# First adaLN modulation group computed straight into feature-on-partition layout, in place of the row matmul and selector fold

A Trainium2 kernel in Tile, reviewed for correctness before it was run.

## The reference

~~~python
import jax, jax.numpy as jnp
from jax import lax
import numpy as np
D_MODEL = 1024
BATCH = 1
SEQ = 128
DEPTH = 1
DEC_BATCH = 1
DEC_SEQ = 512
PAST_LEN = 128
GRID_W = 64
HEAD_DIM = 64
ATTN_DIM = D_MODEL // 2
N_HEADS = ATTN_DIM // HEAD_DIM
N_KV = 2
KV_GROUP = N_HEADS // N_KV
KV_DIM = N_KV * HEAD_DIM
CONV_DIM = D_MODEL - ATTN_DIM
CONV_WIDTH = 3
D_FF = -(-(8 * D_MODEL) // (3 * 256)) * 256
IN_DIM = ATTN_DIM + 2 * KV_DIM + 3 * CONV_DIM
ROT_PAIRS = HEAD_DIM // 4
ROPE_THETA = 10000.0
Q_BLOCK = 128
RMS_EPS = 1e-6
kernel_name = "hymba_diffusion_prefix_step"
def _rms(x, g):
    xf = x.astype(jnp.float32)
    y = xf * lax.rsqrt(jnp.mean(xf * xf, axis=-1, keepdims=True) + RMS_EPS)
    return (y * g.astype(jnp.float32)).astype(x.dtype)
def _axial_rope_tables(n_tokens, dtype):
    rows = n_tokens // GRID_W
    row = jnp.repeat(jnp.arange(rows, dtype=jnp.float32), GRID_W)
    col = jnp.tile(jnp.arange(GRID_W, dtype=jnp.float32), rows)
    inv = 1.0 / (ROPE_THETA ** (jnp.arange(ROT_PAIRS, dtype=jnp.float32) / ROT_PAIRS))
    ang = jnp.stack([row[:, None] * inv, col[:, None] * inv], axis=1)
    return jnp.cos(ang).astype(dtype), jnp.sin(ang).astype(dtype)
def _apply_rope(x, cos, sin):
    b, s, h, _ = x.shape
    xr = x.reshape(b, s, h, 2, 2, ROT_PAIRS)
    x1, x2 = xr[..., 0, :], xr[..., 1, :]
    c = cos[None, :, None]
    sn = sin[None, :, None]
    out = jnp.stack([x1 * c - x2 * sn, x1 * sn + x2 * c], axis=-2)
    return out.reshape(b, s, h, HEAD_DIM)
def _block_attention(q, k, v):
    b, s = q.shape[:2]
    nb = s // Q_BLOCK
    qb = q.reshape(b, nb, Q_BLOCK, N_KV, KV_GROUP, HEAD_DIM).transpose(1, 0, 2, 3, 4, 5)
    scale = HEAD_DIM ** -0.5
    def one_block(qblk):
        sc = jnp.einsum("bqkgd,btkd->bkgqt", qblk, k).astype(jnp.float32) * scale
        p = jax.nn.softmax(sc, axis=-1).astype(v.dtype)
        return jnp.einsum("bkgqt,btkd->bqkgd", p, v)
    out = lax.map(one_block, qb)
    return out.transpose(1, 0, 2, 3, 4, 5).reshape(b, s, ATTN_DIM)
def _short_conv(u, w):
    up = jnp.pad(u, ((0, 0), (1, 1), (0, 0)))
    return w[0] * up[:, :-2] + w[1] * up[:, 1:-1] + w[2] * up[:, 2:]
def _mixer(h, rope, ctx_k, ctx_v, w_in, q_norm, k_norm, conv_w, attn_out_norm, conv_out_norm, w_out):
    b, s, _ = h.shape
    proj = h @ w_in
    q, k, v, gb, gc, u = jnp.split(
        proj, np.cumsum([ATTN_DIM, KV_DIM, KV_DIM, CONV_DIM, CONV_DIM]).tolist(), axis=-1)
    q = _rms(q.reshape(b, s, N_HEADS, HEAD_DIM), q_norm)
    k = _rms(k.reshape(b, s, N_KV, HEAD_DIM), k_norm)
    v = v.reshape(b, s, N_KV, HEAD_DIM)
    if rope is None:
        attn = _block_attention(q, k, v)
    else:
        cos, sin = rope
        q_r = _apply_rope(q, cos, sin)
        k_r = _apply_rope(k, cos, sin)
        k_all = jnp.concatenate([ctx_k, k_r], axis=1)
        v_all = jnp.concatenate([ctx_v, v], axis=1)
        attn = _block_attention(q_r, k_all, v_all)
    y_conv = gb * _short_conv(gc * u, conv_w)
    merged = jnp.concatenate([_rms(attn, attn_out_norm), _rms(y_conv, conv_out_norm)], axis=-1)
    return merged @ w_out, k, v
def _layer(x, cond, rope, ctx_k, ctx_v, norm_mix, norm_ffn, w_ada, b_ada, w_in, q_norm, k_norm,
           conv_w, attn_out_norm, conv_out_norm, w_out, w_gate_up, w_down):
    mod = (jax.nn.silu(cond) @ w_ada + b_ada)[:, None, :]
    sh1, sc1, g1, sh2, sc2, g2 = jnp.split(mod, 6, axis=-1)
    h = _rms(x, norm_mix) * (1 + sc1) + sh1
    mix, k, v = _mixer(h, rope, ctx_k, ctx_v, w_in, q_norm, k_norm, conv_w,
                       attn_out_norm, conv_out_norm, w_out)
    x = x + g1 * mix
    h2 = _rms(x, norm_ffn) * (1 + sc2) + sh2
    gate, up = jnp.split(h2 @ w_gate_up, 2, axis=-1)
    x = x + g2 * ((jax.nn.silu(gate) * up) @ w_down)
    return x, k, v
def setup_inputs(seed: int = 0) -> dict:
    key = jax.random.key(seed)
    ks = jax.random.split(key, 20)
    f = jnp.float32
    nrm = lambda k, shape, s: jax.random.normal(k, shape, f) * s
    return {
        "x_prompt": nrm(ks[0], (BATCH, SEQ, D_MODEL), 1.0),
        "x_sample": nrm(ks[1], (DEC_BATCH, DEC_SEQ, D_MODEL), 1.0),
        "c": nrm(ks[2], (DEC_BATCH, D_MODEL), 1.0),
        "cache_k": nrm(ks[3], (DEC_BATCH, DEPTH, PAST_LEN, N_KV, HEAD_DIM), 1.0),
        "cache_v": nrm(ks[4], (DEC_BATCH, DEPTH, PAST_LEN, N_KV, HEAD_DIM), 1.0),
        "c_ctx": nrm(ks[5], (D_MODEL,), 1.0),
        "norm_mix": 1.0 + nrm(ks[6], (DEPTH, D_MODEL), 0.02),
        "norm_ffn": 1.0 + nrm(ks[7], (DEPTH, D_MODEL), 0.02),
        "w_ada": nrm(ks[8], (DEPTH, D_MODEL, 6 * D_MODEL), 0.5 * D_MODEL ** -0.5),
        "b_ada": nrm(ks[9], (DEPTH, 6 * D_MODEL), 0.02),
        "w_in": nrm(ks[10], (DEPTH, D_MODEL, IN_DIM), D_MODEL ** -0.5),
        "q_norm": 1.0 + nrm(ks[11], (DEPTH, HEAD_DIM), 0.02),
        "k_norm": 1.0 + nrm(ks[12], (DEPTH, HEAD_DIM), 0.02),
        "conv_w": nrm(ks[13], (DEPTH, CONV_WIDTH, CONV_DIM), CONV_WIDTH ** -0.5),
        "attn_out_norm": 1.0 + nrm(ks[14], (DEPTH, ATTN_DIM), 0.02),
        "conv_out_norm": 1.0 + nrm(ks[15], (DEPTH, CONV_DIM), 0.02),
        "w_out": nrm(ks[16], (DEPTH, D_MODEL, D_MODEL), D_MODEL ** -0.5),
        "w_gate_up": nrm(ks[17], (DEPTH, D_MODEL, 2 * D_FF), D_MODEL ** -0.5),
        "w_down": nrm(ks[18], (DEPTH, D_FF, D_MODEL), D_FF ** -0.5),
    }
def reference(x_prompt, x_sample, c, cache_k, cache_v, c_ctx, norm_mix, norm_ffn, w_ada, b_ada,
              w_in, q_norm, k_norm, conv_w, attn_out_norm, conv_out_norm, w_out, w_gate_up, w_down):
    rope = _axial_rope_tables(x_sample.shape[1], x_sample.dtype)
    cond_ctx = c_ctx[None, :]
    xp = x_prompt
    xs = x_sample
    new_k, new_v = [], []
    for l in range(DEPTH):
        params = (norm_mix[l], norm_ffn[l], w_ada[l], b_ada[l], w_in[l], q_norm[l], k_norm[l],
                  conv_w[l], attn_out_norm[l], conv_out_norm[l], w_out[l], w_gate_up[l], w_down[l])
        xp, k_l, v_l = _layer(xp, cond_ctx, None, None, None, *params)
        new_k.append(k_l)
        new_v.append(v_l)
        xs, _, _ = _layer(xs, c, rope, cache_k[:, l], cache_v[:, l], *params)
    ctx_k = jnp.stack(new_k, axis=1)
    ctx_v = jnp.stack(new_v, axis=1)
    return (xp, xs, ctx_k, ctx_v)
_drawn_inputs = setup_inputs
def setup_inputs(seed=0):
    import zlib
    import numpy as np
    out = dict(_drawn_inputs(seed))
    spreads = {}
    factors = {'norm_mix': 2.856,
     'norm_ffn': 8.0,
     'q_norm': 8.0,
     'k_norm': 3.159,
     'attn_out_norm': 8.0,
     'conv_out_norm': 8.0}
    for name, (base, spread) in spreads.items():
        noise = np.random.default_rng([zlib.crc32(name.encode()), seed]).standard_normal(out[name].shape)
        drawn = base * np.exp(spread * noise) if base else spread * noise
        out[name] = __import__('jax').numpy.asarray(drawn.astype(out[name].dtype))
    for name, factor in factors.items():
        out[name] = (out[name] * factor).astype(out[name].dtype)
    return out
~~~

## The kernel before

This version passed the check below.

Parts that the change does not touch are left out, as marked.

~~~python
import itertools
from contextlib import ExitStack
import concourse.bass as bass
import concourse.tile as tile
from concourse import mybir
from concourse.masks import make_identity
from concourse._compat import with_exitstack
F32 = mybir.dt.float32
F32R = mybir.dt.float32r
AF = mybir.ActivationFunctionType
ALU = mybir.AluOpType
AX = mybir.AxisListType
P = 128
D = 1024
KD = D // P
NL = 4
NT = 5
TOK = NT * P
CTX = 4
HD = 64
NH = 8
NKV = 2
GRP = NH // NKV
DFF = 2816
NF = DFF // P
HALF = TOK // 2
NKEY = 640
EPS = 1e-6
CG = 32
SOQ = [0, -300, -300, -300]
P1SEQ = 'm a 0 1 2 3 4 h'
WSP = [0, 2, 3, 6, 7]
P1PRE = 'r0 s0 r1 s1 x10 x00 x01 r3 e00 r2 s2 x11 e01 v0 a0 e10 s3 x20 m0 x21 w0 e11 h00 r4 e20 x30 s4 e30 e21 x31 h01 e31 q01 q00 a1 x40 x41 e40 q02 h02 m1 e41 h12 c0 q04 h13 q03'
XB = 3
XTE = [1, 0, 0, 1, 1, 1, 0, 1, 1, 0]
SEQ = ('c0 k1 q4 k4 C0 F1 k0 K4 Q4 q0 a0 k2 a1 t0 K0 k3 K1 t1 o0 F1 F1 F1 Q0 K2 K3 o1 S0.0 F1 F1 S0.1 F1 '
# ... lines 37 to 46 left out
GB = 6
SOP = [20, 0]
SOF = 0
MXP = 40
PB0 = ('A1', 2, 2)
PB1 = ('A2', 1, 2)
CPP = 50
GSP = 30
GSN = -100
BSE = 60
AOP = 9
NPLAIN = 2
DTM = 3
OLAG = 3
LSTEP = 1
AD = 3
RLA = 7
RLB = 13
G2S = [None, None, None, None, (3, 0), (3, 2), (3, 4), (3, 6)]
G2O = [None, (4, 3)]
SL = [4, 1, 2, 1]
FE = 4
FS = [(0, 0), (0, 1), (0, 2), (0, 3)]
LP = 7
QEV = '00001'
PPO = ''
RSP = 0
CRP = '0e'
PX = 0
DSI = 0
PT = 2
PRB = 4
PHB = 2
XP = 50
XPL = 400
TAT = (0, 1)
AWB = 4
ESP = 420
ADF = [0, 4, 4, 8, 8, 12, 16, 20, 24, 28, 28, 28, 28, 28]
G2R = (1,)
G2P = (4, 9)
RK = (4, 6)
H2D = [(4, 2), (4, 3), (4, 6), (4, 7)]
AO = 6
SOON = 560
SOW = -410
NA = [0, 1]
QTB = 3
WFB = 3
WHB = 4
AHEAD = 3
OSQ = 2
AFB = 4
LOADS = 'x x x x A w A A x A A A w w A A w w A A w'
ADG = [[0], [1, 2], [3, 4], [5, 6], [7]]
O_Q, O_K, O_GB, O_GC, O_U = 0, 512, 768, 1280, 1792
def build(ctx, tc, x_prompt, x_sample, c, cache_k, cache_v, c_ctx, norm_mix, norm_ffn, w_ada, b_ada,
          w_in, q_norm, k_norm, conv_w, attn_out_norm, conv_out_norm, w_out, w_gate_up, w_down,
          rope_c, rope_s, o_prompt, o_sample, o_k, o_v):
    nc = tc.nc
    act, dve, pool, pe, sp = nc.scalar, nc.vector, nc.gpsimd, nc.tensor, nc.sync
    pools = {}
    where = {}
    def open_pool(name, side, names):
        g = tc.tile_pool(name=name, bufs=1, side=side, reuse_waits="tile")
# ... lines 112 to 114 left out
    def open_psum(name, bufs):
        g = tc.tile_pool(name=name, bufs=1, space=bass.MemoryType.PSUM, reuse_waits="tile")
# ... lines 117 to 124 left out
    def T(tag, shape, dt=F32, bufs=1):
        seq[0] += 1
        return pools[where.get(tag, "A")][1].tile(list(shape), dt, tag=tag, bufs=bufs, name=f"{tag}_{seq[0]}")
    def PB(shape=(P, 512), dt=F32, tag="t"):
        seq[0] += 1
        if kept.get(tag):
# ... lines 131 to 134 left out
            w = w[:, :n] if tag != "s" else w
            if tag != "s" and len(shape) > 2:
                names = "abc"[:len(shape) - 1]
                w = w.rearrange("p (" + " ".join(names) + ") -> p " + " ".join(names), **dict(zip(names, shape[1:])))
            return w
        return pools["psum"][1].tile(list(shape), dt, tag=tag, bufs=pbufs[tag], name=f"p{tag}_{seq[0]}")
    def PS2():
        return PB((P, 2, 512), tag="s")
    def T2(shape, dt=F32):
        return T("t2", shape, dt, 2)
# ... lines 145 to 151 left out
    def mm3(out, lh, ll, rh, rl, start, stop, more=False):
        pe.matmul(out, lh, rh, start=start, stop=False, skip_group_check=more)
        pe.matmul(out, lh, rl, start=False, stop=False, skip_group_check=more)
        pe.matmul(out, ll, rh, start=False, stop=stop, skip_group_check=more)
    def rstd_of(ss, n, scale, extra=None, tag="rs"):
        w = ss.shape[1]
# ... lines 158 to 203 left out
    def load(e, later=False):
# ... lines 205 to 208 left out
        a, b = src.shape[1], src.shape[2]
        wf = T("aw", (P, a, b), F32, AWB) if ring == "a" else T("wf", (P, a, b), F32, WFB)
        sp.dma_start(wf, src)
        if ring in "af":
            e[5] = wf
            return
        if later:
            deferred.append((e, wf))
            return
        load_split(e, wf)
    deferred = []
    in_pre = [False]
    def load_split(e, wf):
        key, src, ph, ring, gain, _ = e
        a, b = src.shape[1], src.shape[2]
        wh = T(ring + "h", (P, a, b), F32R, WHB)
        wl = T(ring + "l", (P, a, b), F32R, WHB)
        if gain is None:
            with early(SOQ[key[1]] if key[0] == 'q' else SOW):
                split(wh, wl, wf)
        else:
            for i in range(a):
                g = vec[:, gain + i:gain + i + 1]
                act.activation(wh[:, i], wf[:, i], AF.Copy, scale=g)
                dve.scalar_tensor_tensor(wl[:, i], wf[:, i], g, f32(wh[:, i]), ALU.mult, ALU.subtract)
        e[5] = (wh, wl)
    def load_next(later=False):
        load(order[stream_at[0]], later)
        stream_at[0] += 1
    def W(key):
        p = place[key]
        while not in_pre[0] and stream_at[0] < len(order):
            nxt = order[stream_at[0]][0][0]
            far = p + 1
            while order[p][0][0] == "conv" and far < len(order) and order[far][0][0] == "ada":
                far += 1
            ahead = max(AHEAD, far - p) if order[p][0][0] == "conv" and nxt in ("conv", "ada") else AO if nxt == "o" else AOP if nxt in ("g", "u", "op") else AHEAD
            if stream_at[0] > p + ahead or order[stream_at[0]][2] > phase[0]:
                break
            load_next()
        assert order[p][5] is not None, key
        return order[p][5]
    V_MIX, V_FFN, V_AON, V_CON, V_CW = 48, 56, 64, 68, 72
    ADA = [(5, 0), (2, 0), (2, 1), (3, 0), (3, 1), (4, 0), (4, 1)]
    CONV = [(off, ct) for ct in range(4) for off in (O_GC, O_U, O_GB)]
    for j in range(4):
        plan(("q", j), wi[:, 2 * j:2 * j + 2, O_Q:O_Q + 512])
    for h in range(2):
        plan(("kv", h), wi[:, 4 * h:4 * h + 4, O_K:O_K + 256])
    ada_steps = [(sec, j, h) for sec, j in ADA for h in range(4)]
    for n, (off, ct) in enumerate(CONV + [(None, 0)]):
        if off is not None:
            plan(("conv", off, ct), wi[:, :, off + ct * P:off + (ct + 1) * P])
        for sec, j, h in ada_steps[ADF[n]:ADF[n + 1]]:
            col = sec * D + j * 512
            plan(("ada", sec, j, h), wa[:, 2 * h:2 * h + 2, col:col + 512], 1, "a")
    for j in range(2):
        for kp in range(4):
            plan(("o", j, kp), wo[:, 2 * kp:2 * kp + 2, j * 512:(j + 1) * 512], 2 * j, "w", V_AON + 2 * kp)
    PLAIN, PRODS = ("A11", "A12", "A21", "A22"), ("A11", "S1", "S2", "A12", "S3", "S4", "A22")
    def plan_raw(f, x, ph=3):
        col = f * P + (DFF if x == "u" else 0)
        plan((x, f), wg[:, :, col:col + P], ph, "f")
    def plan_ops(f, names, ph=3):
        for x in names:
            plan(("op", f, x), None, ph, "op")
    for f in range(NF):
        ph = 2 if f < NPLAIN else 3
        plan_raw(f, "g", ph)
        plan_raw(f, "u", ph)
        plan_ops(f, PLAIN if f < NPLAIN else PRODS, ph)
    crow = T("crow", (16, P))
    sp.dma_start(crow[0:8, :], c[0].rearrange("(r q) -> r q", q=P))
    sp.dma_start(crow[8:16, :], c_ctx.rearrange("(r q) -> r q", q=P))
    ada1_order = [(g, h) for g in range(len(ADG)) for h in range(2)]
    ada1 = {}
    def ada1_next():
        g, h = ada1_order.pop(0)
        k0, n = ADG[g][0], len(ADG[g])
        wf = T("af", (P, 4, 2, n * P), F32, AFB)
        for i, sec in enumerate((1, 0)):
            sp.dma_start(wf[:, :, i], wa[:, 4 * h:4 * h + 4, sec * D + k0 * P:sec * D + (k0 + n) * P])
        ada1.setdefault(g, []).append(wf)
    identr = T("identr", (P, P), F32R)
    ident = T("ident", (P, P))
    make_identity(nc, ident)
    warm = T("warm", (P, 1))
    dve.memset(warm, 0.0)
    act.activation(warm, warm, AF.Silu)
    T("gap_a", (P, 8))
    cp = T("cp", (P, KD, CG))
    pool.memset(cp, 0.0)
    rows, rows2 = T("rows", (64, P)), T("rows2", (20, P))
    pool.dma_start(rows[0:48, :], b_ada[0].rearrange("(r q) -> r q", q=P))
    pool.dma_start(rows[48:56, :], norm_mix[0].rearrange("(r q) -> r q", q=P))
    pool.dma_start(rows[56:64, :], norm_ffn[0].rearrange("(r q) -> r q", q=P))
    xs = []
    def x_load():
        xt = T("x", (P, D), F32, NT)
        sp.dma_start(xt, x_dram[len(xs)])
        xs.append(xt)
    feed_order = LOADS.split()
    used_a = [0]
    def feed():
        while feed_order:
            x = feed_order[0]
            if x == "A" and 2 * len(ADG) - len(ada1_order) - used_a[0] >= AFB or x == "w" and len(deferred) >= WFB:
                break
            feed_order.pop(0)
            if x == "A":
                ada1_next()
            elif x == "w":
                load_next(True)
            else:
                x_load()
    feed()
    ones = T("ones", (P, P), F32R)
    dve.memset(f32(ones), 1.0)
    T("gap_b", (P, 8))
    neghalf = T("neghalf", (P, 16))
    dve.memset(neghalf, -0.5)
    act.activation(crow, crow, AF.Silu)
    cps = PB((P, 16))
    pe.transpose(cps, crow, ident[:16, :16])
    cs = T("cs", (P, KD, 2))
    dve.tensor_copy(cs, cps.rearrange("p (c k) -> p k c", c=2))
    dve.tensor_copy(cp[:, :, 0:2], cs)
    sel = T("sel", (P, CG))
    dve.tensor_reduce(sel, ident.rearrange("p (g c) -> p c g", c=CG), AX.X, ALU.add)
    T("selT", (P, 2, P))
    def cond_mm(out, k, w):
        g = k % 4
        pe.matmul(out[CG * g:CG * (g + 1)], cp[:, k], w, start=(k < 4), stop=(k >= KD - 4), skip_group_check=True)
    vec = T("vec", (P, 84))
    nb = T("nb", (P, 2, KD))
    def vec_do():
        vps = PB((P, 64))
        pe.transpose(vps, rows, ident[:64, :64])
        dve.tensor_copy(vec[:, 0:64], vps)
        for i, (bo, no) in enumerate(((8, V_MIX), (32, V_FFN))):
            dve.scalar_tensor_tensor(nb[:, i], vec[:, bo:bo + KD], 1.0, vec[:, no:no + KD], ALU.add, ALU.mult)
    modA = [T(f"modA{i}", (P, KD, 2)) for i in range(2)]
    modB = [T(f"modB{i}", (P, KD, 2)) for i in range(2)]
    def mod_evict(i, f0, n, ps_sc, ps_sh):
        no = (V_MIX, V_FFN)[i]
        bo = (0, 24)[i]
        if ps_sc is not None:
            tmp = T("modt" if phase[0] else "modt0", (P, n, 2), F32, 2)
            dve.tensor_tensor(tmp, ps_sc, vec[:, no + f0:no + f0 + n].unsqueeze(2).to_broadcast([P, n, 2]), ALU.mult)
            dve.tensor_tensor(modA[i][:, f0:f0 + n, :], tmp,
                              nb[:, i, f0:f0 + n].unsqueeze(2).to_broadcast([P, n, 2]), ALU.add)
        if ps_sh is not None:
            dve.tensor_tensor(modB[i][:, f0:f0 + n, :], ps_sh,
                              vec[:, bo + f0:bo + f0 + n].unsqueeze(2).to_broadcast([P, n, 2]), ALU.add)
    hH = [T(f"hH{k}", (P, TOK), F32R) for k in range(KD)]
    hL = [T(f"hL{k}", (P, TOK), F32R) for k in range(KD)]
    res1 = {}
    def ada1_mm(g):
        assert len(ada1.get(g, ())) == 2, g
        n = 2 * P * len(ADG[g])
        rp = PB((P, 512), tag="c")[:, :n]
        for h, wf in enumerate(ada1[g]):
            for i in range(4):
                cond_mm(rp, 4 * h + i, wf[:, i].rearrange("p a b -> p (a b)"))
        res = T("res", (P, 512), F32, 1)[:, :n]
        dve.tensor_copy(res, rp)
        used_a[0] += 2
        feed()
        for i, k in enumerate(ADG[g]):
            res1[k] = [res[:, (a * len(ADG[g]) + i) * P:][:, :P] for a in range(2)]
    def ada1_mod(k):
        mp = PB((P, 2, 1, 2))
        for i in range(2):
            pe.matmul(mp[:, i, 0], res1[k][i], sel[:, 0:2], start=True, stop=True)
        mod_evict(0, k, 1, mp[:, 0], mp[:, 1])
    xT = T("xT", (P, KD, TOK))
    xps = {}
    def x_turn(t, i):
        if i == 0:
            both = PS2() if t < XB else None
            xps[t] = [both[:, a] if t < XB else PB() for a in range(2)]
        for k in range(4):
            pe.transpose(xps[t][i][:, k * P:(k + 1) * P], xs[t][:, (4 * i + k) * P:(4 * i + k + 1) * P], ident)
    def x_evict(t, i):
        dst, src = xT[:, 4 * i:4 * i + 4, t * P:(t + 1) * P], xps[t][i].rearrange("p (k q) -> p k q", q=P)
        if XTE[2 * t + i] == 0:
            act.activation(dst, src, AF.Copy)
        else:
            dve.tensor_copy(dst, src)
    hF, hdone = {}, {}
    def h_do(k, part):
        if k not in hF:
            hF[k] = T("hF", (P, TOK), F32, 2)
        s = (slice(0, 256), slice(256, 512), slice(512, TOK), slice(0, 512))[part]
        cc = int(part == 2)
        a, b = modA[0][:, k, cc:cc + 1], modB[0][:, k, cc:cc + 1]
        if cc == 0:
            act.activation(hF[k][:, s], xT[:, k, s], AF.Identity, bias=b, scale=a)
        else:
            dve.tensor_scalar(hF[k][:, s], xT[:, k, s], a, b, ALU.mult, ALU.add)
        hdone.setdefault(k, []).append(part)
        if k == 0:
            split(hH[k][:, s], hL[k][:, s], hF[k][:, s])
        elif set(hdone[k]) in ({0, 1, 2}, {2, 3}):
            split(hH[k], hL[k], hF[k])
    pe_order = tc.manual_schedule(engines={mybir.EngineType.PE})
    pe_order.__enter__()
    xr = {}
    def x_norm(t):
        junk = T2((P, D), mybir.dt.bfloat16)
        ss = T("ss", (P, 1), F32, 6)
        act.activation(junk, xs[t], AF.Square, accum_out=ss)
        xr[t] = rstd_of(ss, 1, 1.0 / D)
    def x_scale(t):
        dve.tensor_scalar_mul(xs[t], xs[t], xr[t])
    def late_consts(_):
        dve.tensor_copy(identr, ident)
    qacc = []
    def q_mm(k, t):
        if not qacc:
            qa, qb = PS2(), PS2()
            qacc.extend([qa[:, 0], qa[:, 1], qb[:, 0], qb[:, 1], PB(tag="c")])
        wh, wl = W(("q", k // 2))
        s = slice(t * P, (t + 1) * P)
        mm3(qacc[t], hH[k][:, s], hL[k][:, s], wh[:, k % 2], wl[:, k % 2], k == 0, k == KD - 1)
    def vec2_do():
        vps = PB((P, 20))
        pe.transpose(vps, rows2, ident[:20, :20])
        dve.tensor_copy(vec[:, 64:84], vps)
    gain_rows = {nm: T("gn" + nm, (P, HD)) for nm in "qk"}
    def rows2_load():
        for nm, g in (("q", q_norm), ("k", k_norm)):
            sp.dma_start(gain_rows[nm], g[0].partition_broadcast(P))
        sp.dma_start(rows2[0:4, :], attn_out_norm[0].rearrange("(r q) -> r q", q=P))
        sp.dma_start(rows2[4:8, :], conv_out_norm[0].rearrange("(r q) -> r q", q=P))
        sp.dma_start(rows2[8:20, :], conv_w[0].rearrange("w (r q) -> (w r) q", q=P))
    steps = {"r": x_norm, "c": late_consts, "w": lambda i: load_split(*deferred.pop(0)), "p": lambda i: rows2_load(), "s": x_scale, "v": lambda i: (vec_do, vec2_do)[i](), "m": ada1_mod, "a": ada1_mm}
    pre_order = tc.manual_schedule(engines={mybir.EngineType.DVE, mybir.EngineType.Activation, mybir.EngineType.Pool})
    pre_order.__enter__()
    in_pre[0] = True
    for x in P1PRE.split():
        k = int(x[1])
        if x[0] in "hxe":
            {"h": h_do, "x": x_turn, "e": x_evict}[x[0]](k, int(x[2]))
        elif x[0] == "q":
            q_mm(k, int(x[2]))
        else:
            steps[x[0]](k)
    pre_order.__exit__(None, None, None)
    in_pre[0] = False
    ck = T("ck", (P, NKV, HD))
    sp.dma_start(ck, cache_k[0, 0])
    cv = T("cv", (P, NKV, HD))
    sp.dma_start(cv, cache_v[0, 0])
    rows2_load()
    done = {"a": set(), "m": set(), "h": set(), "q": set()}
    for x in P1PRE.split():
        if x[0] in done:
            done[x[0]].add(int(x[1:2] if x[0] in "am" else x[1:]))
    group = {k: g for g, ks_ in enumerate(ADG) for k in ks_}
    in_pre[0] = True
    for k in range(KD):
        if k in WSP:
            load_split(*deferred.pop(0))
            feed()
        for x in P1SEQ.split():
            if x == "m" and k + 1 < KD and k + 1 not in done["m"]:
                ada1_mod(k + 1)
            elif x == "h" and k + 1 < KD:
                for i in (3, 2):
                    if (k + 1) * 10 + i not in done["h"]:
                        h_do(k + 1, i)
            elif x == "a" and k + 2 < KD and group[k + 2] not in done["a"]:
                done["a"].add(group[k + 2])
                ada1_mm(group[k + 2])
            elif x.isdigit() and k * 10 + int(x) not in done["q"]:
                q_mm(k, int(x))
        if k == RK[1]:
            vec2_do()
    in_pre[0] = False
    assert not feed_order and not deferred
    qraw = [None] * NT
    for t in (CTX, 0, 1, 2, 3):
        qraw[t] = T("of", (P, 512), F32, NT)
        if QEV[t] == '1':
            dve.tensor_copy(qraw[t], qacc[t])
        else:
            act.activation(qraw[t], qacc[t], AF.Copy)
    ident = f32(identr)
    close_pool("B0")
    open_pool("B2", "left", "vt KA KB VS qT pr ph pl osq c25 aw es rh rl")
    phase[0] = 1
# ... lines 501 to 546 left out
    KA = T("KA", (P, NKV, 768), F32R)
    KB = T("KB", (P, NKV, 768), F32R)
    VS = T("VS", (P, 6, NKV, 2, HD), F32R)
# ... lines 550 to 554 left out
    def k_turn(st, kt):
        tp = PB((P, 2, NKV, P), F32R)
        for i in range(2):
            for v in range(NKV):
                pe.transpose(tp[:, i, v], st[:, i, v].rearrange("p a d -> p (a d)"), identr)
        ks = slice(kt * P, (kt + 1) * P)
        act.activation(KA[:, :, ks], f32(tp[:, 0]), AF.Copy)
# ... lines 562 to 564 left out
    def kv_mm(t):
        acc = PB((P, 256), tag="c")
        s = slice(t * P, (t + 1) * P)
        for k in range(KD):
# ... lines 569 to 585 left out
    def q_turn(st):
        q = T("qT", (P, NH, P), F32R, QTB)
        for g in range(2):
            tp = PB((P, 4, P), F32R)
            for h in range(4):
                pe.transpose(tp[:, h], st[:, 4 * g + h].rearrange("p a d -> p (a d)"), identr)
            act.activation(q[:, 4 * g:4 * g + 4], f32(tp), AF.Copy)
        return q
    g1 = [T("g1", (P, D), F32, 2) for _ in range(2)]
    PADW = 644
    yf = T("y", (P, 4, PADW - 2))
    ysum = T("ysum", (P, PADW - 2))
    CH = [(0, 384), (384, 256)]
    PIECES = [(0, slice(0, 384), slice(0, 384), slice(1, 385)),
              (1, slice(0, 128), slice(384, 512), slice(385, 513)),
              (1, slice(128, 256), slice(512, 640), slice(515, 643))]
    def conv_mm(off, ct, out):
        wh, wl = W(("conv", off, ct))
        for c0, n in CH:
            acc = PB((P, 512), tag="c")[:, :n]
            for k in range(KD):
                pe.matmul(acc, wh[:, k], hH[k][:, c0:c0 + n], start=(k == 0), stop=False)
                pe.matmul(acc, wh[:, k], hL[k][:, c0:c0 + n], start=False, stop=False)
                pe.matmul(acc, wl[:, k], hH[k][:, c0:c0 + n], start=False, stop=(k == KD - 1))
                if k in (2, 5):
                    yield
            out.append(acc)
            yield
    def conv_steps(ct):
        gps, ups, bps = [], [], []
        gc = T("c25", (P, PADW), F32, 3)[:, :TOK]
        for i, _ in enumerate(conv_mm(O_GC, ct, gps)):
            if i % 3 == 2:
                c0, n = CH[i // 3]
# ... lines 620 to 623 left out
        for a in (0, 513, 514, 643):
            pool.memset(z[:, a:a + 1], 0.0)
        for i, _ in enumerate(conv_mm(O_U, ct, ups)):
            for j, sc, st, sz in PIECES:
                if i % 3 == 2 and j == i // 3:
                    dve.tensor_tensor(z[:, sz], ups[j][:, sc], gc[:, st], ALU.mult)
            yield
# ... lines 631 to 635 left out
        yield from ada_some(1)
        for i, _ in enumerate(conv_mm(O_GB, ct, bps)):
            for j, sc, st, sz in PIECES:
                if i % 3 == 2 and j == i // 3:
                    s1 = slice(sz.start - 1, sz.stop - 1)
                    dve.tensor_tensor(t1[:, s1], bps[j][:, sc], t1[:, s1], ALU.mult)
# ... lines 642 to 648 left out
    ad_pool = tc.tile_pool(name="ad", bufs=1, space=bass.MemoryType.DRAM)
    adp = ad_pool.__enter__()
    ADW = {2: D, 3: D, 4: D, 5: D // 2}
    a_raw = {sec: adp.tile([P, n], F32, tag=f"ar{sec}", name=f"a_raw{sec}") for sec, n in ADW.items()}
    a_sum = {sec: adp.tile([2, n], F32, tag=f"as{sec}", name=f"a_sum{sec}") for sec, n in ADW.items()}
    g2 = []
    gath, res_of = {}, {}
    def ada_burst(n):
        rp = PB(tag="c")
        for h in range(4):
            w = W(("ada",) + ADA[n] + (h,))
# ... lines 660 to 691 left out
    def ada_mod(sec):
        m = gath[sec][:, 96:112].rearrange("p (c f) -> p f c", c=2)
        for f in (0, 4):
            mod_evict(1, f, 4, *((m[:, f:f + 4], None) if sec == 4 else (None, m[:, f:f + 4])))
    ADA_PLAN = ([("b", 0)], [("s", 0)], [("b", 1), ("l", 5)], [("s", 1), ("r", 5)], [("b", 2)], [("s", 2), ("b", 3)],
                [("s", 3), ("l", 2), ("b", 4)], [("s", 4), ("r", 2), ("b", 5)], [("s", 5), ("f", 2), ("l", 3), ("b", 6)],
# ... lines 698 to 711 left out
    def conv_rms():
        sps = PB((P, NT), tag="c")
        for t in range(NT):
            c0 = t * P + (2 if t == CTX else 0)
            pe.matmul(sps[:, t:t + 1], ysum[:, c0:c0 + P], f32(ones)[:, 0:1], start=True, stop=True)
        r = rstd_of(sps, NT, 1.0 / 512, tag="rB")
        rB[:] = [r[:, t:t + 1] for t in range(NT)]
    filler = itertools.chain(*(conv_steps(ct) for ct in range(4)), ada_some(12))
    NFILL = 85
# ... lines 721 to 731 left out
    def att_s(u, h):
        t, v, p = u[0:3]
        q = qT[t][:, v * GRP + 2 * p + h, :]
        s2 = PS2()
        for i, kk in enumerate((KA, KB)):
            for g in range(2):
                pe.matmul(s2[:, g, :320], q, kk[:, v, P + g * 320:P + (g + 1) * 320], start=(i == 0), stop=(i == 1))
        s_in = s2[:, :, :320]
        nm = T("nm", (P, 1), F32, 4)
        with early(SOON):
            dve.tensor_reduce(nm, s_in, AX.XY, ALU.max, negate=True)
        pr = T("pr", (P, NKEY), F32, PRB)
        sm = T("sm", (P, 1), F32, 4)
# ... lines 745 to 754 left out
    GRPS = [(0, 1), (2, 3), (4,)]
    def att_t(u, g):
        kts = GRPS[g]
        n = len(kts)
        tp = PB((P, n, 2, P))
        for i, kt in enumerate(kts):
            for h in range(2):
                pe.transpose(tp[:, i, h], u[3][h][:, kt * P:(kt + 1) * P], ident)
        ph = T("ph", (P, 2, 2, P), F32R, PHB)[:, :n]
        pl = T("pl", (P, 2, 2, P), F32R, PHB)[:, :n]
# ... lines 765 to 767 left out
    def att_o(u, g):
        t, v, p = u[0:3]
        kts = GRPS[g]
        if g == 0:
            if p == 0:
                oe[t, v] = PB((P, 2, 2, P), tag="o")
        ov = oe[t, v][:, p].rearrange("p a q -> p (a q)")
        last = g == len(GRPS) - 1
        for i, kt in enumerate(kts):
            w = VS[:, kt + 1, v].rearrange("p a d -> p (a d)")
            for n, x in enumerate(u[4][g]):
                pe.matmul(ov, w, x[:, i].rearrange("p a q -> p (a q)"), start=(g == 0 and i == 0 and n == 0),
                          stop=(last and i == len(kts) - 1 and n == 1))
        if not last:
            return
# ... lines 783 to 801 left out
    def ctx_s(v):
        s2 = PS2()
        for h in range(GRP):
            for i, kk in enumerate((KA, KB)):
                pe.matmul(s2[:, h // 2, h % 2 * 256:h % 2 * 256 + 256], qT[CTX][:, v * GRP + h, :], kk[:, v, 0:256],
                          start=(i == 0), stop=(i == 1))
        s3 = s2.rearrange("p a (b k) -> p (a b) k", k=256)[:, :, :P]
        nm, sm, rsm = (T(x + "4", (P, GRP), F32, 2) for x in ("nm", "sm", "rsm"))
        pr = T("pr", (P, NKEY), F32, PRB)[:, :512].rearrange("p (h k) -> p h k", k=P)
        with early(SOON):
            dve.tensor_reduce(nm, s3, AX.X, ALU.max, negate=True)
            for h in range(GRP):
                act.activation(pr[:, h], s3[:, h], AF.Exp, bias=nm[:, h:h + 1], accum_out=sm[:, h:h + 1])
# ... lines 815 to 817 left out
    def ctx_t(v):
        tp = PB((P, GRP, P))
        for h in range(GRP):
            pe.transpose(tp[:, h], cu[v][:, h], ident)
        ph = T("ph", (P, GRP, P), F32R, PHB)
        pl = T("pl", (P, GRP, P), F32R, PHB)
# ... lines 824 to 826 left out
    def ctx_o(v):
        ov = PB((P, 2, 2, P), tag="o")
        w = VS[:, 0, v].rearrange("p a d -> p (a d)")
        for n, x in enumerate(cu[v]):
            pe.matmul(ov.rearrange("p a b q -> p (a b q)"), w, x.rearrange("p h q -> p (h q)"), start=(n == 0), stop=(n == 1))
        att_add(CTX, v, ov)
    def att_rms(t):
        sps = PB((P, 1))
        for p in range(2):
            pe.matmul(sps, osq[t][:, p], f32(ones)[:, 0:1], start=(p == 0), stop=(p == 1))
        rA[t] = rstd_of(sps, 1, 1.0 / 512, tag="rA")
    def unit(t, v, p):
# ... lines 839 to 863 left out
    for x in PPO:
        for _ in range(1):
            kept[x] = [PS2() if x == "s" else PB(tag=x)]
    open_pool("X", "left", "x2 x2n g2 sx")
    open_pool("GT", "left", "gap_g gT")
# ... lines 869 to 875 left out
    LO, HI = slice(0, HALF), slice(HALF, TOK)
    FPOS = [(t + 1) * P for t in range(NL)] + [0]
    x2 = [None] * NT
    x2n = {}
    TORD = [[CTX] + list(range(NL))] * 2
    def h2_turn(t):
        cc = 1 if t == CTX else 0
        for g in range(2):
            tp = PB((P, 4, P))
            for i in range(4):
                k = 4 * g + i
                pe.transpose(tp[:, i], x2n[t][:, k * P:(k + 1) * P], ident)
            for i in range(4):
                k = 4 * g + i
# ... lines 890 to 926 left out
    def g2_step(n):
# ... lines 928 to 931 left out
        for i in range(2):
            k = 2 * kp + i
            for cc in range(2):
                g = g2[cc][:, j * 512:(j + 1) * 512]
                if k == 0:
                    dve.tensor_scalar_mul(g, w[:, i], cs[:, k, cc:cc + 1])
                else:
                    dve.scalar_tensor_tensor(g, w[:, i], cs[:, k, cc:cc + 1], g, ALU.mult, ALU.add)
    g2_hi = []
    def g2_sum():
        for g, h in g2_hi:
            ps = PB()
            pe.matmul(ps, ones, h[:, 0], start=True, stop=False)
            pe.matmul(ps, ones, h[:, 1], start=False, stop=True)
            act.activation(g, ps, AF.Copy)
    def g2_out(j):
# ... lines 948 to 962 left out
        for cc in range(2):
            ps = PB()
            pe.matmul(ps, f32(ones), g2[cc][:, cols], start=True, stop=True)
            dve.tensor_tensor(g2[cc][:, cols], ps, bb, ALU.add)
    b_tile("B21")
    b_tile("B11")
    for j in range(2):
        cols = slice(j * 512, (j + 1) * 512)
        for n, t in enumerate(TORD[j]):
            if ("o", j, n) in G2S:
                g2_step(G2S.index(("o", j, n)))
# ... lines 974 to 976 left out
            c0 = t * P + (2 if t == CTX else 0)
            ms = [mix_ctx if t == CTX else mix_half(of[t]), mix_half(yf[:, :, c0:c0 + P], MXP * (j == 0 and n == 0))]
            ab = PS2()
            for half in range(2):
                for p in range(4):
                    wh, wl = W(("o", j, 2 * half + p // 2))
                    mm3(ab[:, half], ms[half][0][:, p], ms[half][1][:, p], wh[:, p % 2], wl[:, p % 2],
                        p == 0, p == 3)
                    if j == 1 and n >= 2 and (half, p) == TAT:
                        h2_turn(TORD[1][n - 2])
                        if n == 3:
                            b_lo(0, 256)
                        if n == 4:
                            with early(XPL):
                                b_lo(256, HALF)
                if j == 0 and half:
                    next(ada_gen, None)
                if j == 0 and CRP == f"{n}{'me'[half]}":
                    conv_rms()
            if j == 0 and n == 1:
                att_rms(NL - 1)
            if j == 0:
                x2[t] = T("x2", (P, D), F32, NT)
                sp.dma_start(x2[t], x_dram[t])
            with early(XP if j == 0 else XPL):
                m = T("mix", (P, 512), F32, 2)
                act.activation(m, ab[:, 1], AF.Copy, scale=rB[t])
                dve.scalar_tensor_tensor(m, ab[:, 0], rA[t], m, ALU.mult, ALU.add)
                e = pool if j == 0 and n < PX else dve
                e.tensor_tensor(m, m, g1[cc][:, cols], ALU.mult)
                e.tensor_tensor(x2[t][:, cols], m, x2[t][:, cols], ALU.add)
# ... lines 1008 to 1023 left out
    gd_pool = tc.tile_pool(name="gd", bufs=1, space=bass.MemoryType.DRAM)
    gd = gd_pool.__enter__()
    def FB():
        return PB((P, 512), tag="f")
    def prod(out, f, a, b, start=True, stop=True, more=False, hook={}):
        w = W(("op", f, a))
        for k in range(4):
            if k in hook:
                hook[k]()
            mm3(out[:, :HALF], w[:, 0, k], w[:, 1, k], *B[b][k], start and k == 0, stop and k == 3, more)
    def plain(f, bs, toks, between=None):
        ps = [FB(), FB()]
        for x, a in zip(ps, ("A1", "A2")):
            for i in (1, 2):
                hook = {between[0][2]: between[1]} if between and (a, i) == between[0][:2] else {}
                prod(x, f, f"{a}{i}", bs[i - 1], i == 1, i == 2, hook=hook)
        if toks is LO:
# ... lines 1041 to 1054 left out
    def ff_out(f, cu):
# ... lines 1056 to 1079 left out
        d = gd.tile([P, 4096], F32, tag=f"gd{f // 2}", name=f"gd_{f // 2}")
# ... lines 1081 to 1107 left out
    def ff_d(f):
        prod(st[f][0], f, "S2", "T2", start=False, more=True)
        st[f][3] = copy_of("u2", st[f][0])
    def ff_e(f):
        b1, b2, b3, u2, p5 = st[f]
        prod(b2, f, "A12", "B21", start=False, more=True)
        cg, cu = T("cg", (P, TOK), F32, 2), cu_of(f)
        act.activation(cg[:, LO], b2[:, :HALF], AF.Silu)
        prod(b1, f, "S3", "T3", start=False, more=True)
        b4 = preload(b1)
        def high():
# ... lines 1119 to 1121 left out
        if f < NF - 1:
            high()
        prod(b3, f, "S4", "B22", start=False, more=True)
        prod(b4, f, "A22", "T4", start=False, more=True)
        if f < NF - 1:
            low()
# ... lines 1128 to 1162 left out
    NPR = NF // 2
    raws, asrc, ops2 = {}, [0], [0]
    fa = {p: T(f"fa{p}", (P, D)) for p in (8, 9, 7, 0, 1, 2, 3, 4, 5, 6, 10)}
    def raw(q, p):
        x = q[0]
        if (x, p) not in raws:
            raws[x, p] = fa[p] if x == "1" else T("fb", (P, D), F32, NPR)
            if x == "1":
                sp.dma_start(raws[x, p], wd[:, 2 * p])
        if x == "2" and (q, p) not in raws:
            raws[q, p] = None
            c = (int(q[1]) - 1) * 512
# ... lines 1175 to 1177 left out
    SRC = [("wf", 3), ("sx", 2), ("ad", AD)]
    SEQ_A = [t for t, n in SRC for _ in range(n)]
    FIRST_A = ["wf", "wf", "wf", "sx", "sx", "wf", "wf", "wf", "sx", "sx"]
# ... lines 1181 to 1209 left out
    def dmm(ps, l, r, first, last, c0=0, n=512):
        for a, (x, y) in enumerate(((0, 0), (0, 1), (1, 0))):
            for c in range(0, n, 256):
                pe.matmul(ps[:, c:c + 256], l[:, x], r[:, y, c0 + c:c0 + c + 256], start=first and a == 0 and c == 0,
                          stop=last and a == 2, skip_group_check=True)
    def settle(t, c0, ps, extra=None, part=False):
        n = ps.shape[1]
# ... lines 1217 to 1234 left out
    def one_later():
        if later and gone[0] % LSTEP == 0:
            settle(*later.pop(0))
        while outs and outs[0][0] <= gone[0]:
            _, t, cols = outs.pop(0)
            sp.dma_start(o_dram[t][:, cols], x2[t][:, cols])
# ... lines 1241 to 1245 left out
    X, V, CX = [FB(), FB()], [FB(), FB()], [FB(), FB()]
    Y = []
    def tok(n):
        return lambda a, c: a[:, :, n * P:(n + 1) * P]
    STAGES = [("11", ("B11", "B12"), [(X, 0, tok(1), 0, 1, 1), (X, 1, tok(2), 0, 1, 1), (CX, 0, tok(0), 0, 1, 0), (CX, 1, tok(0), 1, 1, 0)]),
# ... lines 1251 to 1260 left out
    def ahead(limit):
        if not made:
            for k in range(3):
                first_a.append(a_read(k, "11"))
        while raw_order and rused[0] < RLA + gone[0] * RLB // 10:
            raw(*raw_order.pop(0))
            rused[0] += 1
# ... lines 1268 to 1282 left out
    SUMS = [(0, SL[0], "T1"), (1, SL[1], "T2"), (3, SL[2], "T3"), (5, SL[3], "T4")]
# ... lines 1284 to 1290 left out
    def last_step():
        try:
            next(last_f)
        except StopIteration:
# ... lines 1295 to 1298 left out
            side.extend(T("gT", (P, 5, 512), F32, 3) for _ in range(3))
    for i, (_, _, jobs) in enumerate(STAGES):
        if i == 3:
            Y.extend((PB(), PB()))
        last = i == len(STAGES) - 1
        cut = NPR - DTM if last else NPR
        for p in range(cut):
# ... lines 1306 to 1309 left out
            for bank, n, fn, o, first, fin, *w in jobs:
                dmm(bank[n][:, w[0]:] if w else bank[n], fn(a, c), bs[o], bool(first) and p == 0, bool(fin) and p == NPR - 1, *w)
            gone[0] += 1
            one_later()
            if late and p == LP:
                late.pop()()
            if (i, p) in G2S:
# ... lines 1317 to 1331 left out
        elif i == 4:
            for n in range(2):
                soon(2 + n, 512, X[n], p5[:, n])
            soon(3, 256, X[1][:, 256:512], None, True)
        elif i == 5:
            for n in range(2):
                soon(n, 512, V[n], u2[:, n])
            soon(CTX, 512, CX[1])
        else:
            ahead(1000)
            for m, (bank, n, fn, o, first, fin, *w) in enumerate(jobs):
                c0, nc = w or (0, 512)
                for p in range(cut, NPR):
# ... lines 1345 to 1354 left out
_INS = ["x_prompt", "x_sample", "c", "cache_k", "cache_v", "c_ctx", "norm_mix", "norm_ffn", "w_ada", "b_ada",
        "w_in", "q_norm", "k_norm", "conv_w", "attn_out_norm", "conv_out_norm", "w_out", "w_gate_up", "w_down"]
_OUTS = [((1, 128, 1024), "float32"), ((1, 512, 1024), "float32"),
         ((1, 1, 128, 2, 64), "float32"), ((1, 1, 128, 2, 64), "float32")]
def _rope_constants():
# ... lines 1360 to 1363 left out
    sin = np.zeros((512, 2, 2, 16), np.float32)
    for a, pos in enumerate((tok // 64, tok % 64)):
        ang = pos.astype(np.float32)[:, None] * inv
        cos[:, a, 0] = cos[:, a, 1] = np.cos(ang)
# ... lines 1368 to 1370 left out
def kernel(**inputs):
# ... lines 1372 to 1383 left out
    for name, a in arrays.items():
        args.append(nc.dram_tensor(name, a.shape, _mybir.dt.from_np(a.dtype), kind="ExternalInput").ap())
    for i, (shape, dtype) in enumerate(_OUTS):
        dt = _mybir.dt.from_np(_np.dtype(dtype))
        args.append(nc.dram_tensor(f"out_{i}_dram", shape, dt, kind="ExternalOutput").ap())
# ... lines 1389 to 1393 left out
~~~

## The change

The first scale and shift group (feature tile 0) sits at the head of the critical path, because the first h tile waits for it. The change multiplies the w_ada blocks, as stationary operand, by the two silu(cond) columns. The result lands directly as [feature, cond] in one PSUM tile, and `mod_evict` reads it from there. This removes the PSUM-to-SBUF copy into `res` and the two `sel` matmuls for that group, while the other groups keep the old path.

~~~diff
--- before.py
+++ after.py
@@ -362,10 +362,23 @@
                               vec[:, bo + f0:bo + f0 + n].unsqueeze(2).to_broadcast([P, n, 2]), ALU.add)
     hH = [T(f"hH{k}", (P, TOK), F32R) for k in range(KD)]
     hL = [T(f"hL{k}", (P, TOK), F32R) for k in range(KD)]
     res1 = {}
+    mod1 = {}
+    def ada1_direct():
+        mp = mod1[0] = PB((P, 2, 1, 2), tag="c")
+        for h, wf in enumerate(ada1[0]):
+            for i in range(2):
+                for k in range(4):
+                    pe.matmul(mp[:, i, 0], wf[:, k, i], cs[:, 4 * h + k], start=(h == 0 and k == 0),
+                              stop=(h == 1 and k == 3), skip_group_check=True)
+        used_a[0] += 2
+        feed()
     def ada1_mm(g):
         assert len(ada1.get(g, ())) == 2, g
+        if g == 0:
+            ada1_direct()
+            return
         n = 2 * P * len(ADG[g])
         rp = PB((P, 512), tag="c")[:, :n]
         for h, wf in enumerate(ada1[g]):
             for i in range(4):
@@ -376,8 +389,11 @@
         feed()
         for i, k in enumerate(ADG[g]):
             res1[k] = [res[:, (a * len(ADG[g]) + i) * P:][:, :P] for a in range(2)]
     def ada1_mod(k):
+        if k in mod1:
+            mod_evict(0, k, 1, mod1[k][:, 0], mod1[k][:, 1])
+            return
         mp = PB((P, 2, 1, 2))
         for i in range(2):
             pe.matmul(mp[:, i, 0], res1[k][i], sel[:, 0:2], start=True, stop=True)
         mod_evict(0, k, 1, mp[:, 0], mp[:, 1])
~~~

## The check

The check is the build for the chip, then a run in the instruction-level simulator with its race detector on. The run must end, and the outputs must be finite and agree with the reference within bounds. The ways it can end:

A. it passes
B. a data race: two accesses to the same memory (SBUF, PSUM or DRAM) that nothing orders, a PSUM bank conflict among them
C. a semaphore race: a wait that different increments can meet, or an increment or clear that is not ordered with a wait and can change what the wait sees
D. deadlock or hang: instructions wait on each other for ever, whether the build finds the cycle, the simulator stops, or the run times out
E. NaN or inf turns up in an output or on the way
F. wrong values: finite, but they differ from the reference by more than the check allows
G. a read of memory that was never written or still holds another tile's data, or an access out of bounds
H. the build refuses the kernel: no space, an operand or instruction that the hardware rules do not allow, or a check of the builder such as low-precision accumulation
I. the chip stops the program with an error

## The review, before the run

**Shapes and operands.** `ADG[0]` is `[0]`, so n = 1 and each `af` tile is (P, 4, 2, 128). `wf[:, k, i]` is [128 contraction, 128 features], and `cs[:, 4 * h + k]` is [128, 2]. `mp[:, i, 0]` is [128, 2], so the product has the right orientation. Half h holds k-tiles 4h to 4h+3, as in the load. i = 0 is section 1 (scale) and i = 1 is section 0 (shift), which matches `mod_evict(0, k, 1, mod1[k][:, 0], mod1[k][:, 1])`. Both operands are fp32, as before. Safe.

**Slots.** `mp` holds a "c" bank from `a0` to `m0`. In `P1PRE` the next "c" requests, the fifth `qacc` bank at `q01` and then `a1`, come after `m0`. The old path already needed the `qacc` bank and the `a1` bank together, so there is no new shortage. Safe.

**Load ring.** `used_a[0] += 2; feed()` runs after all 16 matmuls that read the two `af` tiles have been emitted. The refill therefore waits on those reads. The count is the same 2 per group, so the AFB = 4 limit is unchanged. Safe.

**Skipped state.** `res1[0]` is no longer filled, but `ada1_mod(0)` returns early through `mod1`. `res` is first written at `a1`. `cs` is written before any of this and stays live. Tile orders PE against the DVE eviction through `mp`. Safe.

**PSUM accumulation: the least trusted place.** Both sums, `mp[:, 0, 0]` (columns 0–1) and `mp[:, 1, 0]` (columns 2–3), lie in one bank and cover all four quadrants. The loops run h, then i, then k, with `start=(h == 0 and k == 0)`. The issue order is:

1. h0, i0, k0: start; columns 0–1 overwritten and their bits set. k1 to k3 add.
2. h0, i1, k0: start again, in the same bank and the same quadrants. k1 to k3 add to columns 2–3.
3. h1, i0, k0: no start, onto columns 0–1. k1 to k3 follow.
4. h1, i1, k0 to k3: no start, onto columns 2–3.

The Trainium skill, in "PSUM — Partial Sum Buffer", states that a first-matmul flag clears the written bits over the whole 2 KiB bank on the quadrants written, but not the data. So step 2 clears the bits of columns 0–1 while the i = 0 sum is still open. Step 3's k0 finds them clear and overwrites. The contribution of k-tiles 0 to 3 to the scale is lost. The shift sum survives, since no start follows step 2.

The old code avoided this. `cond_mm` starts four groups in four different quadrants, and the old `ada1_mod` finished each product in a single matmul. `dmm` in the same file shows the bank-wide rule being relied on: it sets start only for `c == 0` and lets columns 256 onward find cleared bits. That version passes, so the simulator follows the rule. `skip_group_check=True` on the new matmuls turns off the group check that might have objected.

**Size of the error.** silu(c) has rms near 0.6 and w_ada has deviation 0.5/32, so the scale has deviation about 0.3. Losing half of its 1024 terms leaves an error of about 0.21 on 128 of 1024 features, for both conditions. `modA[0][:, 0]` is wrong by about 0.21 × norm_mix. That puts roughly 0.21 × sqrt(1/8) ≈ 7% relative error into every projection of h. It reaches `o_k` and `o_v` directly, and then both token outputs. A kernel built on three-term float32r splits is not judged at that tolerance.

**NaN, uninitialised reads and races.** Every column read has been written with finite data. All matmuls are on PE in program order, and the eviction waits for them. Nothing hangs or races.

Starting only at (h0, i0, k0), or putting i outermost so that each sum closes before the next opens, would be correct.

Chances: A 5%, B 1%, C 0.5%, D 1.5%, E 0.5%, F 88%, G 1%, H 2%, I 0.5%.

Forecast: F

## The result

The version gave wrong values.

~~~text
output 0 (1, 128, 1024): relative error 4.118e-01 (under 2e-2 is asked for); farthest at (0, 75, 1017): -71.57760620117188 for 8.56353759765625
output 1 (1, 512, 1024): relative error 4.238e-01 (under 2e-2 is asked for); farthest at (0, 227, 597): 108.10338592529297 for 5.0775227546691895
output 2 (1, 1, 128, 2, 64): relative error 7.318e-02 (under 2e-2 is asked for); farthest at (0, 0, 51, 1, 17): -0.7012220025062561 for 0.3094600737094879
output 3 (1, 1, 128, 2, 64): relative error 7.330e-02 (under 2e-2 is asked for); farthest at (0, 0, 124, 1, 21): 2.0311594009399414 for 0.7161755561828613
~~~

## Why

The fault is the start flag and the loop order in `ada1_direct`: `for h, wf in enumerate(ada1[0])`, then `for i in range(2)`, then k, with `start=(h == 0 and k == 0)`. The flag is true twice, once for each i, while both sums stay open until h = 1. Both sums are columns of one tile, `mp = mod1[0] = PB((P, 2, 1, 2), tag="c")`, so they share a PSUM bank. Each output has 128 partitions, so both cover all four quadrants.

The order of events on PE is:

1. h = 0, i = 0: k = 0 starts and k = 1 to 3 add. Columns 0–1 hold the scale sum over k-tiles 0–3.
2. h = 0, i = 1: k = 0 starts again. This clears the written bits of the whole bank, those of columns 0–1 included, and leaves the data. The shift sum over k-tiles 0–3 builds up in columns 2–3.
3. h = 1, i = 0: k = 0 has no start, but finds the bits of columns 0–1 clear, so it overwrites. Tiles k = 1 to 3 add. Columns 0–1 now hold only k-tiles 4–7.
4. h = 1, i = 1: the bits of columns 2–3 are set, so these matmuls add. The shift is complete.

`mod_evict(0, k, 1, mod1[k][:, 0], mod1[k][:, 1])` then builds `modA[0][:, 0]` from half of the scale's contraction, for both conditions. Every value is finite, every access is ordered and `skip_group_check=True` turns off the group check on these matmuls, so nothing is reported before the comparison.

The size agrees. The `setup_inputs` draws give silu of a normal draw an rms near 0.6 and w_ada a deviation of 0.5/32, so the lost half has deviation about 0.21. It falls on 128 of 1024 features, and 0.21 × sqrt(1/8) ≈ 0.074. Divided by the rms of the modulated h in units of the gain, about 1.05, this gives about 7%. The tool shows 7.318e-02 and 7.330e-02 for outputs 2 and 3, the prompt's K and V, which depend on h through one projection and, for K, a norm.

Outputs 0 and 1 stand at 4.118e-01 and 4.238e-01, after attention, the mixer and the feed-forward. The input factors of 8 on `q_norm`, `norm_ffn` and the output norms are a likely reason for the growth, since a larger query gain sharpens the softmax, but no run separates the stages.

No repair is shown. The smallest one is to raise the flag once for the bank: `start=(h == 0 and i == 0 and k == 0)` (not run). The first matmul then clears all bits. The first i = 1 matmul finds columns 2–3 clear and overwrites, and everything after adds. `dmm` relies on the same pattern with `start=first and a == 0 and c == 0`, in a version that passed. Making i the outer loop, with h and k inside, would also do (not run): the second start would then come only after the scale sum is complete, and would clear bits but not data.

Either would be a cure by this reading, since it changes which terms are summed. `skip_group_check=True` is not the cause of the arithmetic; removing it alone would not restore the sum. The early returns in `ada1_mm` and `ada1_mod`, and `used_a[0] += 2` with `feed()`, have nothing to do with it.

The evidence does not show a run with only the flag changed, so a second, smaller error in the new path is not excluded by a run.

## On a chip

Yes, it would do the same harm on a chip: the Trainium skill's page "PSUM — Partial Sum Buffer" gives it as measured on trn2 that a second starting matmul in the same bank and quadrant makes the first group's next matmul overwrite its partial sum, with no error raised. The chip would return wrong scales silently.

## The review in hindsight

The review was right, in cause and in letter. The deciding step was to write out the sixteen matmuls in issue order and ask what the second start does to the sum still open: "step 2 clears the bits of columns 0–1 while the i = 0 sum is still open". It then noted that the old code avoided this, since the starts of `cond_mm` fall in different quadrants, and supported the claim that the simulator follows the rule by pointing at `dmm`, which needs bank-wide clearing to be correct and is in a version that passed.

The estimate of "roughly 0.21 × sqrt(1/8) ≈ 7% relative error" matches the 7.3e-02 of outputs 2 and 3. The review says that the error then reaches both token outputs, but does not estimate its growth there; the run shows about 0.41 and 0.42. This did not affect the forecast, as 7% alone is above the bound of 2e-2.

## What to carry to other kernels

When several accumulation sums are put side by side in one PSUM bank, list the matmuls in issue order and mark every start: a start clears the written bits of the whole bank on the quadrants it writes, so none may fall while another sum there is unfinished. Two orders fit this rule: start only on the first matmul issued in that bank and quadrant, and let later sums in other columns overwrite on cleared bits, or finish one sum before the next begins. For the first, check that the starting matmul covers every quadrant that the later sums write and that the sums use disjoint columns; disjoint partitions within one quadrant are not enough. Look hardest where a change moves sums from separate quadrants, or from single-matmul products, into interleaved multi-step accumulation with `skip_group_check=True`.
